# A change to a kernel

A Trainium2 kernel in raw Bass. Each change is traced through the code before it is run; then its result is given, and at the end why.

## The inputs

From the reference program:

~~~python
D_MODEL = 1024
BATCH = 1
SEQ = 256
DEPTH = 2
HEAD_DIM = 64
N_HEADS = D_MODEL // HEAD_DIM
D_FF = 4 * D_MODEL
DECAY_LORA = 64
AAA_LORA = 64
GATE_LORA = 160
N_SHIFT_MIX = 6
BLOCK_Q = 128
N_A_LAYERS = DEPTH // 2
N_B_LAYERS = DEPTH - N_A_LAYERS
NORM_EPS = 1e-6
GN_EPS = 64e-5
N_MIXERS = 2
NEG = -1e30
D_FF_2 = 4 * D_MODEL
RET_HEADS = 4
RET_DK = D_MODEL // RET_HEADS
RET_DV = 2 * RET_DK
RET_CHUNK = 128
RET_THETA = 10000.0
RET_IN = 2 * RET_HEADS * RET_DK + 2 * RET_HEADS * RET_DV
MOBA_HEADS = 8
MOBA_DH = D_MODEL // MOBA_HEADS
MOBA_BLOCK = 256
MOBA_TOPK = 3
MOBA_QCHUNK = 8
ROPE_THETA = 500000.0
ROPE_DIM = MOBA_DH // 4
MOBA_IN = 3 * MOBA_HEADS * MOBA_DH
_drawn_inputs = setup_inputs
def setup_inputs(seed=0):
    out = dict(first_inputs(seed))
    for name, value in second_inputs(seed + 1).items():
        if name != "x":
            out[name + "_2"] = value
    return out
def setup_inputs(seed=0):
    import zlib
    import numpy as np
    out = dict(_drawn_inputs(seed))
    spreads = {}
    factors = {'rwkv_w1': 8.0,
     'rwkv_w2': 8.0,
     'rwkv_a0': 2.977,
     'rwkv_a1': 3.052,
     'rwkv_a2': 3.171,
     'rwkv_k_k': 4.025,
     'rwkv_lnx_w': 2.787,
     'rwkv_lnx_b': 5.155,
     'kv_norm_g': 2.99,
     'k_norm_g': 5.84,
     'attn_norm_g': 5.918,
     'q_norm_g': 6.089,
     'ln_mlp_post_1_2': 2.787,
     'ln_mix_post_1_2': 2.904}
    for name, (base, spread) in spreads.items():
        noise = np.random.default_rng([zlib.crc32(name.encode()), seed]).standard_normal(out[name].shape)
        drawn = base * np.exp(spread * noise) if base else spread * noise
        out[name] = __import__('jax').numpy.asarray(drawn.astype(out[name].dtype))
    for name, factor in factors.items():
        out[name] = (out[name] * factor).astype(out[name].dtype)
    return out
~~~

## The kernel

This version passes the check below. Parts that the changes do not touch are left out, as marked.

~~~python
from contextlib import ExitStack
import numpy as np
import concourse.bass as bass
from concourse import mybir
F32 = mybir.dt.float32
F32R = mybir.dt.float32r
ACT = mybir.ActivationFunctionType
ALU = mybir.AluOpType
AXX = mybir.AxisListType.X
P = 128
D = 1024
T = 256
# ... lines 13 to 17 left out
NH = 16
# ... lines 19 to 26 left out
GEMMS = [("k", 8, 2), ("v", 8, 2), ("r", 8, 2), ("rwo", 8, 2), ("mlp0", 0, 0),
         ("fk", 8, 2), ("fq", 8, 2), ("fv", 8, 2), ("fo", 8, 2), ("mlp1", 0, 0),
         ("rq", 8, 2), ("rk", 8, 2), ("rv", 8, 4), ("rg", 8, 4), ("reo", 16, 2), ("mlp2", 0, 0),
         ("mq", 8, 2), ("mk", 8, 2), ("mv", 8, 2), ("mo", 8, 2), ("mlp3", 0, 0)]
READER = {"r": "act", "k": "act", "v": "act", "rwo": "sum", "fk": "act", "fv": "act", "fq": "act",
          "fo": "sum", "rq": "dve", "rk": "dve", "rv": "act", "rg": "act", "reo": "sum",
          "mq": "dve", "mk": "dve", "mv": "act", "mo": "sum"}
# ... lines 34 to 38 left out
    for name, kt, nn in GEMMS:
# ... lines 40 to 51 left out
U0, CHUNK0, READ_COUNT, UNITS = plan()
# ... lines 53 to 56 left out
TURNS = [("rwkv", "rwkv_norm_g", 8, True, 0), ("rwo", None, 8, False, 0), ("mlp0", "mlp_norm_g0", 8, True, 0),
         ("kv", "kv_norm_g", 8, True, 0), ("attn", "attn_norm_g", 8, False, 1), ("fo", None, 8, False, 0),
# ... lines 59 to 64 left out
    for name, _, kt, norm, _ in TURNS:
# ... lines 66 to 75 left out
BY_K = ("rwo", "fo", "mo")
# ... lines 77 to 121 left out
def build(nc, a, out):
    with ExitStack() as ctx:
# ... lines 124 to 133 left out
        WFH, WFL = (sb(n, [P, KT * NH], F32R)[:, :] for n in ("wf_high", "wf_low"))
# ... lines 135 to 139 left out
        att_sum = sb("att_sum", [P, NH, MT])
# ... lines 141 to 143 left out
        psum = [ctx.enter_context(nc.psum_tensor(f"bank{i}", [P, 512], F32)) for i in range(8)]
# ... lines 145 to 147 left out
            v = arena[:, off:off + n]
            names = "abcd"[:len(dims)]
            if len(dims) == 1:
                return v
            return v.rearrange(f"p ({' '.join(names)}) -> p {' '.join(names)}", **dict(zip(names, dims)))
        def gain(name, k):
            i = VECS.index(name)
            return vecs[:, i, k:k + 1]
        def bank_kt(b):
            return psum[b][:, :].rearrange("p (a t) -> p a t", a=2)
        norm_ss = small[:, 18:22].rearrange("p (m n) -> p m n", m=2)
        norm_ms, norm_rstd = small[:, 2:4], small[:, 4:6]
        norm_sd = small[:, 6:8]
        post_ss = small[:, 8:12].rearrange("p (m n) -> p m n", m=2)
        post_ms, post_sd, post_rstd = small[:, 12:14], small[:, 14:16], small[:, 16:18]
        eps_col = small[:, 22:23]
        norm_v, norm_w = small[:, 24:26], small[:, 26:28]
        bonus = small[:, 32:64]
        key_rest = small[:, 120:128]
        state_scale = small[:, 64:72]
        gn_sum, gn_var = small[:, 72:80], small[:, 88:96]
        gn_eps = small[:, 23:24]
        XN, JUNK = at(4096, MT, D), at(6144, 2, UN)
# ... lines 171 to 176 stand in the diff
        XM = [at(6144, KT, T), at(4096, KT, T)]
        XA = at(14592, KT, T)
        w1s, a1s, g1s = at(8192, KT, LORA), at(8704, KT, LORA), at(9216, KT, GATE)
        w2s, a2s, g2a, g2b = at(10496, D), at(11520, D), at(12544, D), at(13568, D)
        QUARTER = GATE - P
        rT, kT, V, G = at(14592, KT, T), at(16640, KT, T), at(18688, MT, D), at(20736, MT, D)
        tw, ta, sga, sgb = at(22784, T), at(23040, T), at(23296, T), at(23552, T)
        k16 = kT.rearrange("p k (c t) -> p (k c) t", c=2)
        sT, aT, lwT = at(0, KT, T), at(2080, KT, T), at(4128, KT, T)
        LW = P + 1
        Lx = at(6176, KT * 2, LW)
        E1, E2 = at(8240, KT * 2, LW), at(0, KT * 2, LW)
        kkT, sqT, rn = at(10496, KT, T), at(14592, KT, T), at(22784, T)
        AR = at(4128, KT * 2, 2, P)
        BE = aT
        Y = at(0, MT, D)
        MB, X2, TI_, TT_ = (at(10496 + 1024 * i, 2, KT, HD) for i in range(4))
        PM = [at(1024, 2, KT, HD), at(8240, 2, KT, HD)]
        MBM = [[at(23296, 2, KT, HD), at(0, 2, KT, HD)], [at(1024, 2, KT, HD), at(9264, 2, KT, HD)]]
        FIRST_KEYS = [MBM[0][0], PM[1]]
        M2 = [at(14592, 4, 3, P), raw[:, 2].rearrange("p k n -> p (k n)")[:, UN:4 * UN].rearrange(
            "p (h b t) -> p h b t", h=4, b=3)]
        KB = at(9264, 4, P)
# ... lines 200 to 208 left out
        ones, mids = at(24064, P), small[:, 104:120].unsqueeze(2)
        SPREAD = at(23040, KT, P)
        fK, fKP, fV, fQ = at(0, KT, T), at(8240, NH, T), at(12336, MT, D), at(14384, KT, T)
        fSQ, negc, frn = at(16432, KT, T), at(18480, T), at(18736, T)
        fQ2 = [fQ, fSQ]
        wf, fz, fl = at(18992, KT, NH), at(19120, T), at(19376, T)
        fc, fbias = at(19632, T), at(7600, 1)
        fL, fE, fPT = at(19888, 2, 384), at(20656, 2, 384), at(2048, 4, 384)
# ... lines 217 to 228 left out
        mL, mE, mPT = at(11264, 2, 384), at(12032, 2, 384), at(12800, 2, 384)
        mO = at(13568, MT, D)
        raw_landed = [sem(f"raw_landed{i}") for i in range(RAW_RING)]
        hi_done, lo_done, unit_used = sem("hi_done"), sem("lo_done"), sem("unit_used")
# ... lines 233 to 242 left out
        residual, eps_ready = sem("residual"), sem("eps_ready")
# ... lines 244 to 276 left out
        logits, masked, maxed, expd, e_turned, pt_ready, av_prod, att_out = (sem(n) for n in (
            "logits", "masked", "maxed", "expd", "e_turned", "pt_ready", "av_prod", "att_out"))
# ... lines 279 to 283 left out
        def rope_unit(u):
            return U0["mq"] <= u < U0["mv"]
# ... lines 286 to 339 left out
        def _(act):
            done = [0]
            def hi_unit(u):
                act.wait_ge(raw_landed[u % RAW_RING], raw_full(u))
                for e in range(2):
# ... lines 345 to 348 left out
                    if rope_unit(u):
                        act.activation(rope_halves(high, 0), rope_apart(full, 0), ACT.Copy)
                        high, full = rope_halves(high, 1), rope_apart(full, 1)
                    act.activation(high, full, ACT.Copy).then_inc(hi_done, 1)
# ... lines 353 to 369 left out
            def norm_first():
# ... lines 371 to 377 left out
                for f in range(2):
                    s = slice(f * UN, (f + 1) * UN)
                    act.activation(XN[:, 1, s], X[:, 1, s], ACT.Copy, scale=norm_rstd[:, 1:2]).then_inc(xn_act, 1)
            def fetch(func, i=0):
                act.activation(small[:, i:i + 1], eps_col, func)
            def turn_hi(name, banks=None):
                i = TI[name]
                _, g, kt, _, half = TURNS[i]
                for b in banks or range(kt // 2):
# ... lines 387 to 390 left out
                    if g is None:
                        x = turn_slot(name, b)
                        act.activation(XH[:, x:x + 2], src, ACT.Copy).then_inc(turned_hi, 1)
                        continue
                    for j in range(2):
                        k = 2 * b + j
                        ins = act.activation(XH[:, half * KT + k], src[:, j], ACT.Copy, scale=gain(g, k))
# ... lines 398 to 407 left out
            def by_feature(dst):
                return lambda n, j, b: act.activation(
                    dst[:, 4 * n + 2 * j:4 * n + 2 * j + 2], b[:, :].rearrange("p (a t) -> p a t", a=2), ACT.Copy)
            def squared_and_scaled(dst, g):
                def put(n, j, b):
# ... lines 413 to 416 left out
                    for e in range(2):
                        ins = act.activation(dst[:, k + e], b[:, e * T:(e + 1) * T], ACT.Copy, scale=gain(g, k + e))
                    return ins
                return put
            def by_token_plain(dst):
                return lambda n, j, b: act.activation(dst[:, j, n * UN:(n + 1) * UN], b[:, :], ACT.Copy)
            def by_token(dst, func=ACT.Copy):
                return lambda n, j, b: act.activation(dst[:, j, n * UN:(n + 1) * UN], b[:, :], func,
                                                      scale=norm_rstd[:, j:j + 1])
            def mlp(i, after):
                b, name, t0 = U0[f"mlp{i}"], f"mlp{i}", 4 * MLP_STEPS * i
                def low_half(t):
# ... lines 429 to 434 left out
                    act.activation(UPL[:, t % 4], psum[up_bank(t)][:, T:2 * T], ACT.Copy).then_inc(up_low, 1)
                def hidden_hi(t):
                    act.wait_ge(square_done, t0 + t + 1)
                    act.activation(XH[:, KT + t % 8], HID[:, t % 4], ACT.Copy).then_inc(h_hi, 1)
# ... lines 439 to 474 left out
                        act.wait_ge(pss_done, 4 * i + order.index((0, m)) + 1)
                    act.activation(JUNK[:, m], psum[bank0 + 2 * n + m][:, :], ACT.Square,
                                   accum_out=post_ss[:, m, n:n + 1]).then_inc(pss_done, 1)
                    if n:
                        act.wait_ge(pms_done, 2 * i + m + 1)
                        act.wait_ge(pss_done, 4 * i + q + 1)
                        act.activation(post_sd[:, m:m + 1], post_ss[:, m, 1:2], ACT.Sqrt, scale=1.0 / D,
                                       bias=post_ms[:, m:m + 1]).then_inc(psd_done, 1)
            def head_squares(i, src):
                act.activation(KKSQ if i == 0 else fSQ, src, ACT.Square).then_inc(sq_ready, 1)
            def head_roots(i):
                act.wait_ge(sums_ms, i + 1)
                r = rn if i == 0 else frn
                act.activation(r, r, ACT.Sqrt).then_inc(sums_sd, 1)
            def head_exp(a0, h, L, E):
                act.wait_ge(maxed, a0 + h + 1)
                if h >= 2:
                    act.wait_ge(e_turned, a0 + h - 1)
                for m in range(MT):
                    c0, c1 = (0, P) if m == 0 else (P, 3 * P)
                    ins = act.activation(E[:, h % 2, c0:c1], L[:, h % 2, c0:c1], ACT.Exp,
                                         bias=att_nmax[:, h % 4, m:m + 1],
                                         accum_out=att_sum[:, h % 16, m:m + 1])
# ... lines 498 to 511 stand in the diff
            act.wait_ge(vecs_in, 16)
            def first_turned(b):
                act.wait_ge(turned, b + 1)
                for j in range(2):
                    k = 2 * b + j
                    ins = act.activation(hT[:, k], bank_kt(4 + b)[:, j], ACT.Copy, scale=gain("rwkv_norm_g", k))
                ins.then_inc(hT_ready, 1)
            def first_to_hi(b):
                act.wait_ge(first_mixed, b + 1)
                act.activation(XH[:, 2 * b:2 * b + 2], XM[0][:, 2 * b:2 * b + 2], ACT.Copy).then_inc(first_hi, 1)
            first_turned(0)
            hi_upto(1)
            first_to_hi(0)
            for b in range(1, 4):
                first_turned(b)
            hi_upto(2)
            for b in range(1, 4):
                first_to_hi(b)
            def mix_to_hi(order, half):
                act.wait_ge(mixed, order)
                act.activation(XH[:, half * KT:(half + 1) * KT], XM[order % 2], ACT.Copy).then_inc(mix_hi, 1)
            hi_upto(3)
            act.wait_ge(differences, 4)
            for k in range(KT):
                ins = act.activation(XA[:, k], xxT[:, k], ACT.Copy, scale=gain("mu4", k))
# ... lines 537 to 543 left out
            for q, (dst, func) in enumerate(((tw, ACT.Tanh), (ta, ACT.Copy))):
# ... lines 545 to 564 left out
            act.activation(lwT, sT, ACT.Copy, scale=-float(np.exp(-0.5))).then_inc(lw_ready, 1)
# ... lines 566 to 587 left out
            for b in range(4):
                act.wait_ge(lora2, 8 + b + 1)
                act.activation(G[:, b // 2, (b % 2) * UN:(b % 2 + 1) * UN], psum[4 + b][:, :], ACT.Copy)\
# ... lines 591 to 594 left out
            def keys(c):
                for f in range(2):
                    act.wait_ge(first_masked, 2 * c + f + 1)
                    act.activation(MB[:, f], psum[4 * (1 - c) + f][:, :].rearrange("p (h s) -> p h s", h=KT), ACT.Copy)\
                        .then_inc(beta_ready, 1)
            def corner(c):
                for f in range(2):
                    act.wait_ge(corner_prod, 2 * c + f + 1)
                    act.activation(X2[0:HD, f], psum[4 * c + f][0:HD, :].rearrange("p (h s) -> p h s", h=KT), ACT.Copy)\
# ... lines 604 to 616 left out
            for c in range(2):
# ... lines 618 to 621 left out
                for i in range(5):
                    for f in range(2):
                        act.wait_ge(half_prod, 10 * c + 2 * i + f + 1)
                        act.activation(PM[c][:, f], psum[4 + f][:, :].rearrange("p (h s) -> p h s", h=KT), ACT.Copy)\
# ... lines 626 to 632 left out
                for f in range(2):
                    act.wait_ge(p1_prod, 2 * c + f + 1)
                    act.activation(X2[HD:P, f], psum[4 + f][HD:P, :].rearrange("p (h s) -> p h s", h=KT), ACT.Copy)\
                        .then_inc(p1_ready, 1)
                for f in range(2):
                    act.wait_ge(doubled, 10 * c + 8 + f + 1)
                    act.activation(PM[c][HD:P, f], TT_[HD:P, f], ACT.Copy).then_inc(t22_ready, 1)
                for f in range(2):
                    act.wait_ge(t12_prod, 2 * c + f + 1)
                    act.activation(PM[c][0:HD, f], psum[6 + f][0:HD, :].rearrange("p (h s) -> p h s", h=KT),
                                   ACT.Copy, scale=-1.0).then_inc(t12_ready, 1)
                if c:
                    norm_square(1)
                if c == 0:
                    act.wait_ge(bonus_sum, 1)
                    act.activation(rn, psum[7][:, 0:T], ACT.Copy).then_inc(bonus_copied, 1)
                for g in range(4):
# ... lines 650 to 653 left out
                    act.activation(SR[g % 2], psum[4][:, 0:256], ACT.Copy, scale=-1.0).then_inc(rhs_ready, 1)
                    if c and g == 0:
                        norm_root(1)
                    if c == 0 and g == 0:
                        act.wait_ge(bonus_turned, 1)
                        for q in range(2):
                            act.activation(
                                bonus[:, q * NH:(q + 1) * NH].rearrange("p (b j f) -> p j b f", b=2, j=4),
                                psum[7][:, T + q * P:T + (q + 1) * P].rearrange("p (j w) -> p j w", j=4)[:, :, 0:4]
                                .rearrange("p j (b f) -> p j b f", b=2), ACT.Copy).then_inc(bonus_read, 1)
                    if c == 0:
                        act.wait_ge(keys_turned, g + 1)
                        act.activation(KB, psum[6][:, :].rearrange("p (h s) -> p h s", h=4), ACT.Copy)\
# ... lines 667 to 670 left out
                    act.activation(SA[g % 2], psum[4][:, 256:512], ACT.Copy).then_inc(sa_ready, 1)
# ... lines 672 to 674 left out
                    act.activation(Y[:, c, g * 256:(g + 1) * 256], psum[5][:, 0:256], ACT.Copy).then_inc(y_ready, 1)
# ... lines 676 to 688 left out
            turn_hi("attn")
            read_chunk("fk", 0, squared_and_scaled(fK, "k_norm_g"), True)
            hi_upto(U0["fk"] + 5)
            for q in range(4):
                square("kv", q)
            fetch(ACT.Sqrt)
            root("kv")
            read_chunk("fk", 1, squared_and_scaled(fK, "k_norm_g"), True)
            act.wait_ge(fox_in, 16 * 3)
            act.activation(WFH, wf.rearrange("p k n -> p (k n)"), ACT.Copy).then_inc(wf_hi, 1)
            hi_upto(U0["fq"] + 3)
            head_roots(1)
            act.wait_ge(sums_ready, 2)
            read_chunk("fq", 0, squared_and_scaled(fQ, "q_norm_g"), True)
            read_chunk("fq", 1, squared_and_scaled(fQ, "q_norm_g"), True)
            hi_upto(U0["fv"] + 3)
            head_roots(2)
            act.wait_ge(f_abs, 1)
            act.activation(fl[0:NH, :], fl[0:NH, :], ACT.Exp, scale=-1.0).then_inc(f_abs, 1)
            act.wait_ge(f_abs, 2)
            act.activation(fl[0:NH, :], fl[0:NH, :], ACT.Ln, bias=1.0).then_inc(f_ln, 1)
            act.wait_ge(rstd_done, NORM0[TI["kv"]] + 1)
            read_chunk("fv", 0, by_token(fV), True)
# ... lines 712 to 717 stand in the diff
            hi_upto(U0["fo"] + 3)
            turn_hi("fo", (2, 3))
            hi_upto(U0["fo"] + 4 + 1)
            turn_hi("mlp1", (0, 1))
            hi_upto(U0["fo"] + 4 + 2)
            turn_hi("mlp1", (2, 3))
            fetch(ACT.Sqrt)
            mlp(1, "ret")
            square("ret", 0)
            square("ret", 1)
            turn_hi("ret", (2, 3))
            square("ret", 2)
            square("ret", 3)
            root("ret")
            hi_upto(U0["rv"])
            act.wait_ge(rstd_done, NORM0[TI["ret"]] + 1)
            for n in range(4):
                read_chunk("rv", n, by_token(rV), True)
            def head_sums_of_squares(h):
                for m in range(MT):
                    act.wait_ge(ret_prod, 2 * h + m + 1)
                    if h:
                        act.wait_ge(ret_ss, 2 * h + m - 1)
# ... lines 741 to 765 left out
            turn_hi("reo", (2, 3))
            read_chunk("rg", 3, gates_of)
            fetch(ACT.Sqrt, 30)
            hi_upto(U0["reo"] + 3)
            turn_hi("reo", (4, 5))
            hi_upto(U0["reo"] + 4)
            turn_hi("reo", (6, 7))
            post_norm(0, lambda n: U0["reo"] + 4 * (n + 1), 0)
            turn_hi("mlp2", (0, 1))
            hi_upto(U0["mlp2"] + 2)
            turn_hi("mlp2", (2, 3))
            mlp(2, None)
            act.wait_ge(rstd_done, NORM0[TI["mlp2"]] + 1)
            post_norm(1, lambda n: U0["mlp2"] + MLP_UNITS - 1 + n, 2)
            turn_hi("moba", (0, 1))
            hi_upto(U0["mq"] + 2)
            turn_hi("moba", (2, 3))
            for q in range(4):
                square("moba", q)
            hi_upto(U0["mq"] + 3)
            root("moba")
            hi_upto(U0["mv"] + 2)
            act.wait_ge(rstd_done, NORM0[TI["moba"]] + 1)
            read_chunk("mv", 0, by_token(mV))
# ... lines 790 to 795 stand in the diff
            hi_upto(U0["mo"] + 3)
            turn_hi("mo", (2, 3))
            fetch(ACT.Sqrt)
            post_norm(2, lambda n: U0["mo"] + 3 + n, 0)
            turn_hi("mlp3", (0, 1))
            hi_upto(U0["mlp3"] + 2)
            turn_hi("mlp3", (2, 3))
            mlp(3, None)
            act.wait_ge(rstd_done, NORM0[TI["mlp3"]] + 1)
            post_norm(3, lambda n: U0["mlp3"] + MLP_UNITS - 1 + n, 2)
        @block.vector
        def _(dve):
            done = [0]
            steps = [0]
            def step(ins):
                steps[0] += 1
                ins.then_inc(dve_step, 1)
                dve.wait_ge(dve_step, steps[0])
            def lo_unit(u):
                for e in range(2):
                    ks = slice(e * UK // 2, (e + 1) * UK // 2)
                    dve.wait_ge(hi_done, 2 * u + e + 1)
                    low, full = wlo[:, u % SPLIT_RING, ks], raw[:, u % RAW_RING, ks]
                    high = whi[:, u % SPLIT_RING, ks].bitcast(F32)
# ... lines 820 to 823 left out
            def lo_upto(n):
                while done[0] < min(n, UNITS):
                    lo_unit(done[0])
                    done[0] += 1
# ... lines 828 to 964 left out
                dve.tensor_scalar(r, psum[bank][:, 0:T], scale, eps, ALU.mult, ALU.add).then_inc(sums_ms, 1)
            def head_inverses(i):
                r = rn if i == 0 else frn
                dve.wait_ge(sums_sd, i + 1)
                if i == 0:
                    step(dve.tensor_scalar(r, r, 1e-12, None, ALU.max))
                dve.reciprocal(r, r).then_inc(rn_ready, 1)
            def head_sums(i, scale, eps):
                head_means(i, scale, eps)
                head_inverses(i)
            def att_norm(a0, g, dh, O):
                per = 512 // (MT * dh)
                h0, h1 = g * per, (g + 1) * per
                dve.wait_ge(expd, a0 + h1)
                s = att_sum[:, h0:h1]
                step(dve.reciprocal(s, s))
                dve.wait_ge(av_prod, a0 + h1)
                src = psum[6 + g % 2][:, :].rearrange("p (h m d) -> p m h d", h=per, m=MT)
                for m in range(MT):
                    ins = dve.tensor_tensor(
                        O[:, m, h0 * dh:h1 * dh].rearrange("p (h d) -> p h d", h=per), src[:, m],
                        s[:, :, m:m + 1].broadcast_to((P, per, dh)), ALU.mult)
                ins.then_inc(att_out, 1)
# ... lines 988 to 993 stand in the diff
                            dve.wait_ge(expd, a0 + h - 1)
                        dve.scalar_tensor_tensor(L[:, h % 2], psum[h % 2][:, 0:384], scale, CAUSAL,
                                                 ALU.mult, ALU.add).then_inc(masked, 1)
                        dve.wait_ge(masked, a0 + h + 1)
                        for m in range(MT):
                            c0, c1 = (0, P) if m == 0 else (P, 3 * P)
                            ins = dve.tensor_reduce(att_nmax[:, h % 4, m:m + 1], L[:, h % 2, c0:c1], AXX, ALU.max,
                                                    negate=True)
                        ins.then_inc(maxed, 1)
                    g = h - 4
                    if 0 <= g < heads - 1 and g % per == per - 1:
                        att_norm(a0, g // per, dh, O)
                turn_lo(name, (0, 1))
                att_norm(a0, 3, dh, O)
                lo_upto(U0[name] + 3)
                turn_lo(name, (2, 3))
            dve.memset(eps_col, NORM_EPS).then_inc(eps_ready, 1)
            dve.memset(gn_eps, GN_EPS).then_inc(eps_ready, 1)
            norm_first()
            def mix_tiles(order, mu, ks):
                for k in ks:
                    ins = dve.scalar_tensor_tensor(XM[order % 2][:, k], xxT[:, k], gain(f"mu{mu}", k), hT[:, k],
                                                   ALU.mult, ALU.add)
# ... lines 1017 to 1076 left out
            step(dve.tensor_copy(mids, Lx[:, :, HD:HD + 1]))
            mid2 = mids.rearrange("p (k c) o -> p k (c o)", c=2)
            step(dve.tensor_tensor(state_scale, Lc[:, :, 0, P], mid2[:, :, 0], ALU.subtract))
            step(dve.tensor_tensor(state_scale, state_scale, mid2[:, :, 1], ALU.add))
            dve.tensor_tensor(Lx, Lx, mids.broadcast_to((P, 2 * KT, LW)), ALU.subtract).then_inc(centred, 1)
# ... lines 1082 to 1240 left out
            def normed_keys(b):
                dve.wait_ge(rn_spread, 4 + b + 1)
                for f in range(2):
                    s = slice(f * HD, (f + 1) * HD)
                    ins = dve.tensor_tensor(fKP[s, 2 * b + f:NH:8], bank_kt(4 + b)[s], fK[s, b:KT:4], ALU.mult)
# ... lines 1246 to 1255 left out
            lo_upto(U0["fv"] + 1)
            normed_keys(2)
            normed_keys(3)
            lo_upto(U0["fv"] + 2)
            head_means(2, 1.0 / HD, 0.0)
            dve.wait_ge(f_prod, 1)
            dve.wait_ge(fox_in, 16 * 3)
            step(dve.tensor_copy(fc[0:NH, :], psum[5][0:NH, T:2 * T]))
            step(dve.tensor_tensor(fz[0:NH, :], psum[5][0:NH, 0:T], fc[0:NH, :], ALU.add))
            step(dve.tensor_tensor(fz[0:NH, :], psum[6][0:NH, 0:T], fz[0:NH, :], ALU.mult))
            dve.tensor_scalar(fz[0:NH, :], fz[0:NH, :], fbias[0:NH, :], None, ALU.add).then_inc(f_z, 1)
            dve.wait_ge(f_z, 1)
            dve.scalar_tensor_tensor(fl[0:NH, :], fz[0:NH, :], -1.0, fz[0:NH, :], ALU.mult, ALU.max)\
                .then_inc(f_abs, 1)
            lo_upto(U0["fv"] + 3)
            head_inverses(2)
            dve.wait_ge(f_ln, 1)
            step(dve.scalar_tensor_tensor(fz[0:NH, :], fz[0:NH, :], 0.0, fl[0:NH, :], ALU.min, ALU.subtract))
            step(dve.memset(fl, 1.0))
            step(dve.tensor_tensor_scan(fc[0:NH, :], fl[0:NH, :], fz[0:NH, :], 0.0, ALU.mult, ALU.add))
            dve.tensor_scalar(negc[0:NH, :], fc[0:NH, :], -8.0, None, ALU.mult).then_inc(negc_ready, 1)
            lo_upto(U0["fv"] + 4)
            dve.wait_ge(acc_read["act"], READ_COUNT[CHUNK0["fq"] + 1][1])
# ... lines 1279 to 1285 stand in the diff
            turn_lo("mlp1", (2, 3))
            mlp(1, "ret")
            stats("ret")
            lo_upto(U0["rq"] + 3)
            dve.wait_ge(ret_in, 16 * 3)
            dve.wait_ge(row_ready, 1)
            dve.tensor_tensor(rCOS, psum[6][:, 0:T], rCOS, ALU.mult)
            step(dve.tensor_tensor(rSIN, psum[6][:, 0:T], rSIN, ALU.mult))
            cos2 = rCOS.unsqueeze(1).broadcast_to((P, 2, T))
            sin2 = rSIN.unsqueeze(1).broadcast_to((P, 2, T))
            for i, (name, dst) in enumerate((("rq", rQ), ("rk", rK))):
                for n in range(2):
                    g = CHUNK0[name] + n
                    ue = U0[name] + 2 * (n + 1)
                    lo_upto(ue + 1)
                    dve.wait_ge(unit_used, 2 * (ue))
                    for j in range(2):
                        h, s = 2 * n + j, j
                        src = bank_kt((g % 2) * 2 + j)
                        dve.tensor_tensor(rA[s], src, cos2, ALU.mult)
                        ins = dve.tensor_tensor(rB[s], src, sin2, ALU.mult)
                        ins.then_inc(acc_read["dve"], 1)
                        dve.wait_ge(acc_read["dve"], READ_COUNT[g][1] - 1 + j)
                        dve.tensor_tensor(dst[:, h, 0], rA[s][:, 0], rB[s][:, 1], ALU.subtract)
# ... lines 1310 to 1391 left out
            lo_upto(U0["mv"] + 4)
            lo_upto(U0["mo"] + 1)
            attention(NH, MOBA_H, MOBA_D ** -0.5, mL, mCAUSAL, MOBA_D, mO, "mo")
# ... lines 1395 to 1401 left out
        def _(pool):
# ... lines 1403 to 1417 left out
            def gate(r):
# ... lines 1419 to 1421 left out
                bs = bonus[:, c * NH + (r % 2) * 8:c * NH + (r % 2) * 8 + 8]
# ... lines 1423 to 1459 left out
            pool.dma_start(fbias[0:NH, :], a["f_bias"]).then_inc(fox_in, 16)
# ... lines 1461 to 1465 left out
            for f in range(2):
                pool.dma_start(fKP[HD * (1 - f):HD * (1 - f) + 1, f:NH:2, :], negc[8 * f:8 * f + 8, :])\
# ... lines 1468 to 1488 left out
        def _(pe):
# ... lines 1490 to 1550 left out
            def chunk(name, n, form, half=0, kts=KT, ready=None, by_rows=False, mids=(), parts=None):
# ... lines 1552 to 1555 left out
                for kg in range(kts // UK):
                    u = U0[name] + n * (kts // UK) + kg
                    for first_kt, work in mids:
# ... lines 1559 to 1561 left out
                    for k in range(UK):
# ... lines 1563 to 1565 left out
                        for first_kt, work in mids:
# ... lines 1567 to 1583 left out
                        if form == "token":
# ... lines 1585 to 1611 left out
            def mlp(i, after):
                b, name, t0 = U0[f"mlp{i}"], f"mlp{i}", 4 * MLP_STEPS * i
                def up(u, j, kg):
                    for k2 in range(0, UK, 2):
                        kt = kg * UK + k2
                        pe.wait_ge(lo_done, 2 * u + k2 // 2 + 1)
                        if j == 0 and kt == 0 and i >= 2:
                            pe.wait_ge(turned_hi, SPLIT0[TI[name]] + 1)
                            w = [(psum[up_bank(f)], whi[:, u % SPLIT_RING, e, f * P:(f + 1) * P],
                                  wlo[:, u % SPLIT_RING, e, f * P:(f + 1) * P], e) for e in range(2) for f in range(UK)]
                            for bank, wh, wl, e in w:
                                if e == 0:
                                    pe.matmul(bank[:, 0:T], wh, XH[:, 0], start=True, stop=False)
                                pe.matmul(bank[:, 0:T], wl, XH[:, e], start=False, stop=False)
                            pe.wait_ge(turned_lo, SPLIT0[TI[name]] + 1)
                            for bank, wh, _, e in w:
                                if e == 0:
                                    pe.matmul(bank[:, T:2 * T], wh, XL[:, 0], start=False, stop=False)
                                else:
                                    ins = pe.matmul(bank[:, :], wh, XHL[:, 1].rearrange("p h t -> p (h t)"),
                                                    start=False, stop=False)
                            ins.then_inc(unit_used, 1)
                            continue
                        if j == 0:
                            pe.wait_ge(turned_lo, SPLIT0[TI[name]] + kt // 2 + 1)
                        for f in range(UK):
                            t = 4 * j + f
# ... lines 1639 to 1645 stand in the diff
                                pe.matmul(bank[:, :], whi[:, u % SPLIT_RING, k2 + e, cols],
                                          XHL[:, kt + e].rearrange("p h t -> p (h t)"), start=(kt + e == 0), stop=False)
                            for e in range(2):
                                ins = pe.matmul(bank[:, 0:T], wlo[:, u % SPLIT_RING, k2 + e, cols], XH[:, kt + e],
                                                start=False, stop=(kt + e == KT - 1))
                            if f == UK - 1:
                                ins.then_inc(unit_used, 1)
                            elif kt + 2 == KT:
                                ins.then_inc(up_done, 1)
                def down(u, n, j):
                    if n == 0:
                        pe.wait_ge(h_lo, t0 + 4 * (j + 1))
                    end = j == MLP_STEPS - 1
                    by_rows = end and n == 1 and after is None
                    for q in range(UK * MT):
                        k, m = (q % UK, q // UK) if by_rows else (q // MT, q % MT)
                        if m == 0 and k % 2 == 0:
                            pe.wait_ge(lo_done, 2 * u + k // 2 + 1)
                        if end and n == 1 and after and q == UK:
                            feed(after, 0)
                        ins = passes(psum[2 + 2 * n + m][:, :], (XH, XL), (whi, wlo),
                                     (slice(None), KT + 4 * (j % 2) + k, slice(m * P, (m + 1) * P)),
                                     (slice(None), u % SPLIT_RING, k), j == 0 and k == 0, end and k == UK - 1)
                        if by_rows and q == UK - 1:
# ... lines 1670 to 1706 left out
                if h >= 2:
                    pe.wait_ge(masked, a0 + h - 1)
                for m in range(MT):
                    c0, n = (0, P) if m == 0 else (P, T)
                    ins = pe.matmul(psum[h % 2][:, c0:c0 + n], q_of(h)[:, m * P:(m + 1) * P], k_of(h)[:, 0:n],
                                    start=(m == 0), stop=(m == 1))
                ins.then_inc(logits, 1)
            def attention(a0, heads, dh, q_of, k_of, E, PT, V_, name, O):
                per = 512 // (MT * dh)
                def values(g):
                    pe.wait_ge(pt_ready, a0 + g + 1)
                    if g % per == 0 and g // per >= 2:
                        pe.wait_ge(att_out, a0 // 4 + g // per - 1)
                    o = psum[6 + (g // per) % 2][:, (g % per) * MT * dh:(g % per + 1) * MT * dh]
                    v = V_[:, :, g * dh:(g + 1) * dh]
                    pt = PT[:, g % (4 if dh < P else 2)]
                    for q, (m, ks, first) in enumerate(((0, 0, g % per == 0), (1, 0, False), (1, 1, False))):
                        for t in range(0, P, dh):
                            ins = pe.matmul(o[t:t + dh, m * dh:(m + 1) * dh], pt[:, q * P + t:q * P + t + dh],
                                            v[:, ks], start=first, stop=(q == 2 and g % per == per - 1))
                    ins.then_inc(av_prod, 1)
                for h in range(heads + 3):
                    if 2 <= h + 1 < heads:
# ... lines 1730 to 1742 stand in the diff
                        pe.wait_ge(att_out, a0 // 4 + 2)
                        turn(name, O, (0, 1))
                    g = h - 3
                    if g >= 0 and dh == P:
                        values(g)
                    elif g >= 0 and g % 2:
                        values(g - 1)
                        values(g)
            def att_last(a0, name, O):
                def ahead():
                    pe.wait_ge(att_out, a0 // 4 + 3)
                    turn(name, O, (2,))
                    pe.wait_ge(att_out, a0 // 4 + 4)
                    turn(name, O, (3,))
                return ahead
            pe.wait_ge(ident_in, 16)
            turn_first()
            def decay_and_rate():
                for k in range(KT):
                    for q, (w, x) in enumerate(((w1s, XM[1]), (a1s, XA))):
                        ins = pe.matmul(psum[4][q * LORA:(q + 1) * LORA, 0:T], w[:, k], x[:, k], start=(k == 0),
                                        stop=(k == KT - 1))
                        if k == KT - 1:
# ... lines 1766 to 1774 left out
            chunk("k", 0, "feature", 0, parts=(lambda b: pe.wait_ge(first_hi, b + 1), lambda b: pe.wait_ge(first_lo, b + 1)))
            pe.wait_ge(lora_in, 16 * 16)
            chunk("k", 1, "feature", 0)
            pe.wait_ge(mixed, 3)
            decay_and_rate()
            chunk("v", 0, "token", 1, ready=lambda b: pe.wait_ge(mix_lo, 1))
# ... lines 1781 to 1802 left out
            chunk("v", 1, "token", 1)
# ... lines 1804 to 1817 left out
            chunk("r", 0, "feature", 0, ready=lambda b: pe.wait_ge(mix_lo, 2), mids=((2, key_spread), (4, gates)))
# ... lines 1819 to 2077 left out
            chunk("fk", 0, "feature", ready=split_ready("kv", False))
            chunk("fk", 1, "feature")
            chunk("fq", 0, "feature", 1, ready=lambda b: pe.wait_ge(turned_lo, SPLIT0[TI["fo"]]),
                  mids=((4, lambda: head_sums(1, fSQ)),))
            chunk("fq", 1, "feature", 1, mids=((2, lambda: head_spread(1, frn)),))
            def query_sums_and_forget():
                pe.wait_ge(spread_read, 8)
                head_sums(2, fSQ)
                pe.wait_ge(fox_in, 16 * 3)
                pe.wait_ge(wf_lo, 1)
                for k in range(KT):
                    cols = slice(k * NH, (k + 1) * NH)
                    pe.matmul(psum[5][0:NH, :], WFH[:, cols], XHL[:, k].rearrange("p h t -> p (h t)"), start=(k == 0),
                              stop=False)
                    pe.matmul(psum[5][0:NH, 0:T], WFL[:, cols], XH[:, k], start=False, stop=(k == KT - 1))
                spread_row(norm_rstd, 6, 0, NH).then_inc(f_prod, 1)
            def query_spread():
                pe.wait_ge(f_z, 1)
                head_spread(2, frn)
            chunk("fv", 0, "token", mids=((4, query_sums_and_forget),))
            def fox_query(h):
                return fQ2[h % 2][:, h // 2]
            def fox_key(h):
                return fKP[:, h]
            def first_logits():
                pe.wait_ge(acc_read["act"], READ_COUNT[CHUNK0["fv"]][1])
                pe.wait_ge(spread_read, 12)
# ... lines 2105 to 2111 stand in the diff
            def ret_row():
                pe.wait_ge(rstd_done, NORM0[TI["ret"]] + 1)
                spread_row(norm_rstd, 6, 0, P).then_inc(row_ready, 1)
            chunk("rq", 0, "feature", ready=split_ready("ret", False), mids=((6, ret_row),))
            chunk("rq", 1, "feature")
            for n in range(2):
                chunk("rk", n, "feature")
            for n in range(4):
                chunk("rv", n, "token")
            def ret_scores(h):
                for m in range(MT):
                    o = psum[4 + h][:, 0:T] if m == 0 else psum[4 + h][:, T:T + P]
                    for e in range(2):
                        ins = pe.matmul(o, rK[:, h, e, m * P:(m + 1) * P], rQ[:, h, e, m * P:T],
                                        start=(m == 0 and e == 0), stop=(m == 1 and e == 1))
                ins.then_inc(scores, 1)
            def all_scores():
                pe.wait_ge(rotated, 2 * RET_H)
                for h in range(RET_H):
                    ret_scores(h)
            def ret_values(h):
                if h < 2:
                    pe.wait_ge(decayed, 2 if h == 0 else 4)
                else:
# ... lines 2136 to 2151 left out
            chunk("rg", 0, "token", mids=((4, all_scores),))
            chunk("rg", 1, "token", mids=((4, first_values),))
            chunk("rg", 2, "token")
            chunk("rg", 3, "token", mids=((0, last_values), (4, first_head)))
# ... lines 2156 to 2159 left out
                    pe.wait_ge(ret_out, 8)
                    turn("reo", rG, (4, 5))
                if b == 5:
                    turn("reo", rG, (6, 7))
                pe.wait_ge(turned_lo, SPLIT0[TI["reo"]] + b + 1)
            chunk("reo", 0, "token", 1, kts=2 * KT, ready=reo_ready)
            chunk("reo", 1, "token", 1, kts=2 * KT, by_rows=True)
            feed_by_rows("mlp2")
            mlp(2, None)
            feed_by_rows("moba")
            chunk("mq", 0, "feature", parts=parts_of("moba"))
            def moba_row():
                pe.wait_ge(rstd_done, NORM0[TI["moba"]] + 1)
                spread_row(norm_rstd, 6, 0, P).then_inc(row_ready, 1)
            chunk("mq", 1, "feature", mids=((2, moba_row),))
            chunk("mk", 0, "feature")
            chunk("mk", 1, "feature")
            chunk("mv", 0, "token")
            def moba_query(h):
                return mQ[:, h]
            def moba_key(h):
                return mK[:, h]
            def first_block_logits():
                pe.wait_ge(acc_read["act"], READ_COUNT[CHUNK0["mv"]][1])
# ... lines 2184 to 2190 stand in the diff
            mlp(3, None)
def pack(w):
    k, n = w.shape
    return w.reshape(k // 512, UK, P, n // UN, UN).transpose(3, 0, 2, 1, 4).reshape(-1, P, UK * UN)
def pack_mlp(w_in, w_out):
    up, down = pack(w_in), pack(w_out)
    units = [up[0], up[1]]
    for j in range(1, MLP_STEPS):
        units += [up[2 * j], up[2 * j + 1], down[j - 1], down[MLP_STEPS + j - 1]]
    units += [down[MLP_STEPS - 1], down[2 * MLP_STEPS - 1]]
    return np.stack(units)
def by_partition(w):
    return w.reshape(-1, P, w.shape[1]).transpose(1, 0, 2).reshape(P, -1)
def laid_out(i):
    f = {k: np.asarray(v) for k, v in i.items()}
    o = {"x": f["x"].reshape(MT, P, D).transpose(1, 0, 2)}
    per = {"rwkv_norm_g": f["rwkv_norm_g"][0], "w0": f["rwkv_w0"][0], "a0": f["rwkv_a0"][0],
           "k_k": f["rwkv_k_k"][0], "k_a": f["rwkv_k_a"][0], "r_k": f["rwkv_r_k"][0],
           "kv_norm_g": f["kv_norm_g"], "k_norm_g": f["k_norm_g"], "attn_norm_g": f["attn_norm_g"][0],
           "q_norm_g": f["q_norm_g"][0], "mlp_norm_g0": f["mlp_norm_g"][0], "mlp_norm_g1": f["mlp_norm_g"][1],
           "ln_mix_pre_0": f["ln_mix_pre_0_2"], "ln_mlp_pre_0": f["ln_mlp_pre_0_2"],
           "ln_mix_pre_1": f["ln_mix_pre_1_2"], "ln_mlp_pre_1": f["ln_mlp_pre_1_2"]}
    per |= {f"mu{m}": f["rwkv_mu"][0, m] for m in range(6)}
    o["vecs"] = np.stack([per[n].reshape(KT, P).T for n in VECS], 1).reshape(P, -1)
# ... lines 2215 to 2221 left out
    o["f_bias"] = np.concatenate([f["kv_f_bias"].reshape(-1)[::2], f["kv_f_bias"].reshape(-1)[1::2]]).reshape(NH, 1)
    cols = np.arange(D).reshape(RET_H, P, 2).transpose(0, 2, 1).reshape(-1)
    ret, mo = f["w_in_0_2"], f["w_in_1_2"]
    w = {"r": f["rwkv_w_rkv"][0, 0], "k": f["rwkv_w_rkv"][0, 1], "v": f["rwkv_w_rkv"][0, 2],
         "rwo": f["rwkv_w_o"][0], "fk": f["kv_w"][:, :D], "fv": f["kv_w"][:, D:2 * D],
         "fq": f["attn_w_q"][0], "fo": f["attn_w_o"][0],
         "rq": ret[:, :D][:, cols], "rk": ret[:, D:2 * D][:, cols], "rv": ret[:, 2 * D:4 * D], "rg": ret[:, 4 * D:],
         "reo": f["w_out_0_2"], "mq": mo[:, :D], "mk": mo[:, D:2 * D], "mv": mo[:, 2 * D:], "mo": f["w_out_1_2"]}
# ... lines 2230 to 2246 left out
~~~

## The check

Each version is built for the chip and then run in the instruction-level simulator with its race detector on. The run must end, and the outputs must be finite and agree with the reference within bounds. A version can fail by a data race, a semaphore race, a deadlock, NaN or inf, wrong values, a read of memory that it has not written, or a refusal by the build. The simulator fills memory that was never written with NaN and refuses most reads of bytes that still belong to an earlier tile.

## Change 1, to the kernel above

~~~diff
--- before.py
+++ after.py
@@ -171,6 +171,8 @@
         UPL, UPZ, HID = at(8240, 4, T), at(9264, 2, T), at(9776, 4, T)
         def squares_order(i):
             return ((0, 0), (0, 1), (1, 0), (1, 1)) if i in (0, 3) else ((0, 0), (1, 0), (0, 1), (1, 1))
+        def probabilities_bank(g):
+            return 4 + g if g < 2 else 2 + g % 2
         def up_bank(t):
             return (0, 1, 2, 3)[t] if t < 4 else (6, 7, 0, 1)[t % 4]
         hT, xxT = at(0, KT, T), at(2048, KT, T)
@@ -498,14 +500,15 @@
                 ins.then_inc(expd, 1)
             def attention(a0, heads, L, E, PT, ring, name):
                 for h in range(1, heads + 1):
-                    if h < heads:
+                    if 2 <= h < heads:
                         head_exp(a0, h, L, E)
                     if h >= 1:
                         g = h - 1
                         act.wait_ge(e_turned, a0 + g + 1)
                         if g >= ring:
                             act.wait_ge(av_prod, a0 + g - ring + 1)
-                        act.activation(PT[:, g % ring], psum[2 + g % 2][:, 0:384], ACT.Copy).then_inc(pt_ready, 1)
+                        act.activation(PT[:, g % ring], psum[probabilities_bank(g)][:, 0:384], ACT.Copy)\
+                            .then_inc(pt_ready, 1)
             act.wait_ge(eps_ready, 1)
             fetch(ACT.Sqrt)
             norm_first()
@@ -712,6 +715,7 @@
             fetch(ACT.Exp)
             hi_upto(U0["fo"] + 1)
             head_exp(0, 0, fL, fE)
+            head_exp(0, 1, fL, fE)
             read_chunk("fv", 1, by_token(fV))
             attention(0, NH, fL, fE, fPT, 4, "fo")
             turn_hi("fo", (0, 1))
@@ -790,6 +794,7 @@
             fetch(ACT.Exp)
             hi_upto(U0["mo"] + 1)
             head_exp(NH, 0, mL, mE)
+            head_exp(NH, 1, mL, mE)
             read_chunk("mv", 1, by_token(mV))
             attention(NH, MOBA_H, mL, mE, mPT, 2, "mo")
             turn_hi("mo", (0, 1))
@@ -988,6 +993,8 @@
             def attention(a0, heads, scale, L, CAUSAL, dh, O, name):
                 per = 512 // (MT * dh)
                 for h in range(heads + 4):
+                    if h == 2:
+                        lo_upto(U0[name] + 1)
                     if h < heads:
                         dve.wait_ge(logits, a0 + h + 1)
                         if h >= 2:
@@ -1279,7 +1286,6 @@
             for f in (1, 0):
                 for b in range(4):
                     normed_queries(f, b)
-            lo_upto(U0["fo"] + 1)
             attention(0, NH, 1.0 / 8, fL, fCAUSAL, HD, fO, "fo")
             residual_chunks("fo", "mlp1")
             lo_upto(U0["mlp1"] + 2)
@@ -1639,7 +1645,7 @@
                             bank = psum[up_bank(t)]
                             if kt == 0 and t >= 6:
                                 pe.wait_ge(up_sum, t0 + (t - 5 if t < 8 else t - 3))
-                            if t == 2 and kt == 0 and i < 2:
+                            if t == 3 and kt == 0 and i < 2:
                                 feed(name, 1)
                             cols = slice(f * P, (f + 1) * P)
                             for e in range(2):
@@ -1730,13 +1736,13 @@
                         head_logits(a0, h + 1, q_of, k_of)
                     g = h - 1
                     if 0 <= g < heads:
-                        if g == 0:
+                        if g == 2:
                             pe.wait_ge(acc_read["act"], READ_COUNT[CHUNK0["mv" if a0 else "fv"] + 1][1])
                         pe.wait_ge(expd, a0 + g + 1)
                         if g >= 2:
                             pe.wait_ge(pt_ready, a0 + g - 1)
                         for s in range(3):
-                            ins = pe.transpose(psum[2 + g % 2][:, s * P:(s + 1) * P], E[:, g % 2, s * P:(s + 1) * P],
+                            ins = pe.transpose(psum[probabilities_bank(g)][:, s * P:(s + 1) * P], E[:, g % 2, s * P:(s + 1) * P],
                                                ident[:, :])
                         ins.then_inc(e_turned, 1)
                     if h == heads + 1:
@@ -2105,7 +2111,7 @@
                 pe.wait_ge(bias_in, 16 * 4)
                 for h in range(2):
                     head_logits(0, h, fox_query, fox_key)
-            chunk("fv", 1, "token", mids=((1, query_spread), (7, first_logits)))
+            chunk("fv", 1, "token", mids=((1, query_spread), (6, first_logits)))
             attention(0, NH, HD, fox_query, fox_key, fE, fPT, fV, "fo", fO)
             both_columns("fo", split_ready("fo"), att_last(0, "fo", fO), "mlp1")
             mlp(1, "ret")
@@ -2184,7 +2190,7 @@
                 pe.wait_ge(roped, 8)
                 for h in range(2):
                     head_logits(NH, h, moba_query, moba_key)
-            chunk("mv", 1, "token", mids=((7, first_block_logits),))
+            chunk("mv", 1, "token", mids=((6, first_block_logits),))
             attention(NH, MOBA_H, MOBA_D, moba_query, moba_key, mE, mPT, mV, "mo", mO)
             both_columns("mo", split_ready("mo"), att_last(NH, "mo", mO))
             feed_by_rows("mlp3")
~~~

### Trace

1. Hunks in order.
- New `probabilities_bank(g)`: g=0→4, 1→5, then 2, 3, 2, 3.
- ACT `attention`: loop exps start at h=2; PT copies read the new bank.
- ACT, fo and mo: `head_exp(…, 1)` is issued before `read_chunk("fv"/"mv", 1)`.
- DVE `attention`: `lo_upto(U0[name] + 1)` at h=2; the call before the fo attention is removed.
- PE `mlp`: `feed(name, 1)` moves from t=2 to t=3 for i<2.
- PE `attention`: the `acc_read["act"]` wait moves from g=0 to g=2; transposes target the new bank.
- PE mids of `fv` 1 and `mv` 1: logits at 6 instead of 7.

2. Bank map. By `GEMMS`, with the mlp entries adding no chunks, k is 0-1, v 2-3, r 4-5, rwo 6-7, fk 8-9, fq 10-11, fv 12-13, fo 14-15. The ret names take 16-29, mq 30-31, mk 32-33, mv 34-35. The printed `(g % 2) * 2 + j` puts fv 0 and mv 0 in banks 0,1 and fv 1 and mv 1 in banks 2,3. Logits use banks 0,1, so issuing them during chunk 13 or 35 needs the chunk-0 reads. `first_logits` and `first_block_logits` still wait for those. Position 6 exists, since `UK`=4 and each of these two chunks has eight k tiles; `ret_row` already uses 6.

3. Can the early ACT exp deadlock? ACT waits `maxed >= 2` for head 1 before it reads chunk 13. DVE h=0 and h=1 need logits 1 and 2, both issued by PE inside chunk 13, before that chunk's end. The logits wait on fv 0's read, `spread_read >= 12` and the bias, none of which needs ACT past this point. DVE h=0,1 has no `expd` wait. So maxed reaches 2, ACT continues, and PE finishes chunk 13 independently. For moba a0=16, the values are 17 and 18, with the same order. Closed.

4. Does the moved low split block anyone? Chunk 13 needs low units through fv+3; `lo_upto(U0["fv"] + 4)` precedes attention. Unit fo is split at h=2, before DVE takes logits 3. ACT ran `hi_upto(U0["fo"] + 1)` before its exps, so `hi_done` arrives. PE at loop h=2 issues logits 3 after `masked >= 2`, already given. At h=3 it needs masked 3, which follows the split. The split can need old units to be used, and PE finishes all of fv without it. In moba the explicit `lo_upto(U0["mo"] + 1)` remains, so the h=2 call does nothing.

5. Banks 4 and 5 for g=0,1. Earlier fox users include the query spread and the forget product in bank 5. DVE reads all of these before entering attention; PE transposes only after `expd >= 1`, which follows maxed, which follows those reads in DVE's strict FIFO. For moba, bank 4/5 users are mlp2's second down column and the norm's turns. Their residual and split reads precede the moba GEMMs, whose results are inputs of these logits. `moba_row` writes bank 6. No live reader remains.

6. Transpose reuse. PE g=0 writes bank 4, ACT copies it after `e_turned >= 1`; g=1 writes bank 5. At g=2 bank 2 is new to the transposes: its previous content is chunk 13 or 35, now protected by the moved acc_read wait, which covers bank 3 too. At g=3 `pt_ready >= 2` is harmlessly strong. At g=4 `pt_ready >= 3` proves bank 2's g=2 copy complete; g=15 waits for 14, covering g=13 in bank 3. ACT and PE therefore work in different banks, as the Trainium skill's PSUM page requires.

7. At the tail, `turn(name, O, (0, 1))` presumably goes to banks 4,5, matching `bank_kt(4 + b)` elsewhere. By then values 0 and 1 have waited for pt_ready 1 and 2, so both copies ended.

8. E slots. Head 1 goes to E slot 1, which has no previous head. Head 2 waits `e_turned >= 1` before reusing slot 0; head 3 waits 2. fE occupies 20656-21424 and fV 12336-14384, disjoint. mE occupies 12032-12800; its new early writer still follows all moba rope work through `roped` and logits. `att_nmax` has four slots and head 1 uses its own.

9. V ordering: `values(0)` starts at PE h=4 for fox, or h=3 for moba, after the g=2 wait in the same or an earlier trip. The chunk-1 V is thus written before any value product, even for late heads.

10. The feed move. At i=0,1, step t=2 starts bank 2 with `start=True`, now before `feed(name, 1)`. Bank 2 is the first token tile of rwo's or fo's second output column, which DVE reads for the residual. Does anything else order that read? Before t=0 PE waits `turned_lo >= SPLIT0+1`. That count comes from DVE's first split of the MLP input, inside `residual_chunks("fo", "mlp1")`, as only the (2,3) split is printed outside. If DVE reads tile (1,0) before that split, strict FIFO closes the overwrite; if it splits first, bank 2 can be overwritten while unread. The bodies of `residual_chunks` and `feed` are left out, so this order is not settled. Bank 3 remains behind the feed, whose residual wait covers the second column.

11. Does the later feed deadlock? It needs the second-column residual, independent of bank 2's up products. Units of the first pair need only the first split; `kt=2` waits for the next. Later input tiles 4-7 are read in the second up unit, after the feed at t=3, kt=0. No cycle appears.

12. Weighing. The attention hunks close with printed waits; their riskiest access is the transpose into bank 2 at g=2, closed by the moved `acc_read` wait. The remaining risk is bank 2 in the MLP start, which would be a data race if DVE splits before reading (1,0). No printed line shows that order, so the forecast leans to a pass with real doubt.

Verdict before the run: it passes the check (chance of passing: 62 in 100).

### Result

The version failed with a data race.

~~~text
PsumBankConflict: PSUM bank conflict (core 0): PE WRITE(bank2) and the earlier DVE READ(bank2) both use PSUM bank 2, partitions 0-31, and nothing orders them: the earlier instruction is DVE instruction #318 and engine PE is only synchronized with DVE instructions through #315.
Prior Instruction I-3600 : DVE TensorTensor wait:S[unit_used]>=32 out=[dt.float32@X_set+512:[[2048, 128], [1, 512]]] in=[dt.float32@X_set+512:[[2048, 128], [1, 512]], dt.float32@bank2_set:[[512, 128], [1, 512]]] op=AluOpType.add  update:S[residual]++1
Current Instruction I-8289 :  PE Matmult out=[dt.float32@bank2_set:[[512, 128], [1, 512]]] in=[dt.float32r@XHL_set:[[8192, 128], [1, 512]], dt.float32r@whi_set+256:[[4096, 128], [1, 128]]] start_tensor_calc=True stop_tensor_calc=False tile_size=(128, 128) tile_position=(0, 0) 
~~~

## Trying a fix

Step 10's bank 2 race: the matmul is `up` at t=2; DVE #318, adding into `X_set+512` after `unit_used>=32` (sixteen units through rwo, so i=0), reads it beyond PE's #315. The t == 3 guard is the fault; `feed(name, 1)` must precede bank 2's first overwrite.

~~~diff
--- before.py
+++ after.py
@@ -1646,5 +1646,5 @@
                             if kt == 0 and t >= 6:
                                 pe.wait_ge(up_sum, t0 + (t - 5 if t < 8 else t - 3))
-                            if t == 3 and kt == 0 and i < 2:
+                            if t == 2 and kt == 0 and i < 2:
                                 feed(name, 1)
                             cols = slice(f * P, (f + 1) * P)
~~~

The feed's wait again precedes the first start=True matmul into bank 2, for both i=0 and i=1, as in the passing kernel. The attention hunks stay. Their risk is a fault hidden behind this early stop: transposes in banks 4 and 5, the earlier second exp, or logits at 6. The printed waits order each of these, and slot reuse in the split rings needs only units used before position 6. A pass is likely. Chance of passing: 90 in 100.

The patched version passed the check.

The patch cures the fault by giving back one line of the change: up products of t=2 no longer run ahead of the feed. The run clears the remaining hunks together, none alone, and no chip ran it. "`feed(name, 1)` must precede" is too strong: any wait that covers the read would do. "The printed waits order each of these" and the ring-slot claim rest partly on left-out lines, as does "The feed's wait".

## Why change 1 failed

The Trainium skill's PSUM page gives the deciding rule: TensorE and VectorE may not use one bank and quadrant at once. Before the change `feed` stood ahead of the first write there and ordered the read; its body is left out, but the clean run bears this out. On a chip an overlap raises `PSUM_COLLISION`, and an earlier write would destroy the sum.

The trace in hindsight. Step 10 found the place and asked the right question, then left it open: "The bodies of `residual_chunks` and `feed` are left out, so this order is not settled." Step 12 turned that into a pass.

The printed code points the other way. The first split covers input tiles 0 and 1, features 0 to 255, which lie in the first output column of 512, so it does not need the second column at all. The second column lies in banks 2 and 3, since an odd chunk gives `(g % 2) * 2 + j`, and `up_bank` reaches bank 2 first at t=2. The removed guard stood exactly there.

Step 10 also looked for the order inside `residual_chunks("fo", "mlp1")`, while the run stopped earlier, at rwo with mlp0, which the guard `i < 2` covers as well.

Step 4 miscounts the logits: `head_logits(a0, h + 1, …)` issues logits 3 at PE loop h=1 after `masked >= 1`, and at loop h=2 it issues logits 4 after `masked >= 2`. Its conclusion stands, since both counts come before DVE's split at h=2. The counts of steps 6 and 9, on which the moved `acc_read` wait depends, hold.

To carry over. When a call that guards PSUM reuse moves later in a tile loop, list the bank of each tile passed over, and require that a remaining wait covers that bank's last reader. A wait for input data from another output column does so only where that reader comes before the awaited signal in its engine's order, or was itself waited for ahead of that signal, and has completed by then.
